# A change to a kernel

A Trainium2 kernel in raw Bass. Each change is traced through the code before it is run; then its result is given, and at the end why.

## The inputs

From the reference program:

~~~python
D_MODEL = 1024
BATCH = 1
SEQ = 256
DEPTH = 2
QBLK = 128
NORM_EPS = 1e-6
ROPE_BASE = 10000.0
MAX_POS_OFFSET = 4096
A_HEADS = 8
A_HEAD_DIM = 64
IDX_HEADS = 4
IDX_DIM = 64
DSA_TOPK = 256
A_WIDTH = A_HEADS * A_HEAD_DIM
B_HEADS = 4
B_QK_DIM = 64
B_V_DIM = 128
RET_CHUNK = 128
B_WIDTH = B_HEADS * B_V_DIM
C_HEADS = 4
C_QK_DIM = 64
C_V_DIM = 128
C_WIDTH = C_HEADS * C_V_DIM
D_HEADS = 8
D_NOPE_DIM = 64
D_ROPE_DIM = 32
D_V_DIM = 64
D_Q_LORA = 256
D_KV_LORA = 128
D_WIDTH = D_HEADS * D_V_DIM
EVEN_MIX_WIDTH = A_WIDTH + B_WIDTH
ODD_MIX_WIDTH = C_WIDTH + D_WIDTH
EVEN_WIDTHS = (A_WIDTH, A_WIDTH, A_WIDTH, A_WIDTH,
               IDX_HEADS * IDX_DIM, IDX_DIM, IDX_HEADS,
               B_HEADS * B_QK_DIM, B_HEADS * B_QK_DIM,
               B_WIDTH, B_WIDTH)
ODD_WIDTHS = (C_HEADS * 2 * C_QK_DIM, C_HEADS * 2 * C_QK_DIM,
              C_WIDTH, C_WIDTH,
              D_Q_LORA, D_KV_LORA, D_ROPE_DIM, D_WIDTH)
EVEN_IN = sum(EVEN_WIDTHS)
N_MEM = 256
def setup_inputs(seed=0):
    out = dict(first_inputs(seed))
    for name, value in second_inputs(seed + 1).items():
        if name != "x":
            out[name + "_2"] = value
    return out
def setup_inputs(seed=0):
    import zlib
    import numpy as np
    out = dict(_drawn_inputs(seed))
    spreads = {}
    factors = {'diff_subln': 4.51,
     'mla_q_norm': 8.0,
     'mla_kv_norm': 8.0,
     'a_cmp_pe_k_2': 8.0,
     'a_cmp_pe_v_2': 8.0,
     'b_w_mem_kv_2': 2.913,
     'ffn_conv_b_2': 8.0}
    for name, (base, spread) in spreads.items():
        noise = np.random.default_rng([zlib.crc32(name.encode()), seed]).standard_normal(out[name].shape)
        drawn = base * np.exp(spread * noise) if base else spread * noise
        out[name] = jnp.asarray(drawn.astype(out[name].dtype))
    for name, factor in factors.items():
        out[name] = (out[name] * factor).astype(out[name].dtype)
    return out
~~~

## The kernel

This version passes the check below. Parts that the changes do not touch are left out, as marked.

~~~python
import math
from contextlib import ExitStack
import numpy as np
import concourse.bass as bass
from concourse import mybir
F = mybir.dt.float32
R = mybir.dt.float32r
I32 = mybir.dt.int32
ALU = mybir.AluOpType
ACT = mybir.ActivationFunctionType
AX = mybir.AxisListType.X
P = 128
T = 256
DM = 1024
# ... lines 15 to 21 left out
POST = dict(e="post0", o="post1")
NRAW = 4
NSPLIT = 6
MIX_ORDER = dict(e=(0, 1, 2, 3, 4, 5, 6, 7), o=(4, 5, 6, 7, 0, 1, 2, 3), a=(6, 7, 0, 1, 2, 3, 4, 5), b=(6, 7, 0, 1, 2, 3, 4, 5))
def span(start, n):
    return list(range(start, start + n))
def stream_plan():
    plan = []
    K8 = span(0, 8)
    def unit(name, key, cols, kts, layer=0, split=True):
        plan.append(dict(name=name, key=key, layer=layer, cols=np.array(cols), kts=kts, split=split))
    def tiles(name, key, cols, layer=0, only=None):
        for t, c in enumerate(range(0, len(cols), P)):
            if only is None or t in only:
                unit(name, key, cols[c:c + P], K8, layer)
    def chunk(name, key, cols, kts=K8, layer=0, split=True):
# ... lines 38 to 47 stand in the diff
    turned = []
    for base in (2372, 2628):
        for s in (0, 32):
            for h in range(4):
                turned += span(base + 64 * h + s, 32)
    tiles("e_rot", e, turned)
    chunk("e_bv", e, span(2884, 512))
    tiles("e_q", e, span(0, 512))
    tiles("e_k", e, span(512, 512))
    tiles("e_ag", e, span(1536, 512))
    chunk("e_bg", e, span(3396, 512))
    chunk("e_out", "w_out_even", span(0, DM), list(MIX_ORDER["e"]))
    o = "w_in_odd"
    chunk("o_lora", o, span(2048, 384))
    chunk("o_v", o, span(1024, 512))
    tiles("o_q", o, span(0, 512))
    tiles("o_kr", o, span(2432, 32) * 2 + (span(2448, 16) + span(2432, 16)) * 2)
    qcols = []
    for h in range(8):
        qcols += span(96 * h, 96) + span(96 * h + 80, 16) + span(96 * h + 64, 16)
# ... lines 68 to 70 left out
    for h in range(8):
        kn += span(128 * h, 64)
        kv += span(128 * h + 64, 64)
    unit("o_ukv", "mla_w_ukv", kn + kv, [0])
    tiles("o_dg", o, span(2464, 512))
    tiles("o_k", o, span(512, 512))
# ... lines 77 to 106 left out
    for nm in "kv":
# ... lines 108 to 142 left out
    ps = np.arange(P)
# ... lines 144 to 169 left out
class Engine:
# ... lines 171 to 176 left out
    def wait_ge(self, topic, *key):
        t = self.tally
        if t.sems is None:
            return
        v = t.at[topic, key] if key else t.count.get(topic, 0)
        if v > self.seen.get(topic, 0):
            self.i.wait_ge(t.sems[topic], v)
            self.seen[topic] = v
    def sig(self, topic, *key, by=1):
        self.tally.mark(topic, key, by)
        return (self.tally.sems[topic] if self.tally.sems else None), by
    def fill(self, bank, *emptied_by):
        for step in self.emptied.get(bank, ()):
            self.wait_ge(*step)
        self.emptied[bank] = emptied_by
def listed(text):
    return [tuple(int(w) if w.isdigit() else w for w in step.split()) for step in text.split(",")]
# ... lines 194 to 210 stand in the diff
        pe=listed("""
        T 1 1 0, T 1 1 1, chunk e_av 0 0, chunk e_av 1 0, clow e_av 0 0, chunk e_av 2 0, chunk e_av 0 1, chunk e_av 1 1, chunk e_av 3 0,
        clow e_av 0 1, clow e_av 1 0, clow e_av 1 1, chunk e_av 2 1, clow e_av 2 0, clow e_av 2 1, chunk e_av 3 1, clow e_av 3 0,
        clow e_av 3 1, tile e_idx 0, tile e_idx 1, tile e_idx 2, tlow e_idx 0, tlow e_idx 1, tlow e_idx 2, tile e_rot 0, tlow e_rot 0,
        tile e_rot 1, tlow e_rot 1, iw, score 0, tile e_rot 2, tlow e_rot 2, score 1, tile e_rot 3, tlow e_rot 3, chunk e_bv 0 0,
        chunk e_bv 1 0, clow e_bv 0 0, clow e_bv 1 0, chunk e_bv 0 1, clow e_bv 0 1, tile e_q 0, chunk e_bv 2 0, chunk e_bv 1 1,
        chunk e_bv 2 1, clow e_bv 1 1, clow e_bv 2 0, clow e_bv 2 1, chunk e_bv 3 0, chunk e_bv 3 1, clow e_bv 3 0, tlow e_q 0,
        clow e_bv 3 1, tile e_q 1, tlow e_q 1, tile e_q 2, tlow e_q 2, rets 0, brow, tile e_q 3, tlow e_q 3, tile e_k 0, tlow e_k 0,
        rets 2, retv 0, retv 1, tile e_k 1, tlow e_k 1, retv 2, retv 3, tile e_k 2, tile e_k 3, tlow e_k 2, tlow e_k 3, tile e_ag 0,
        tile e_ag 1, log d0, tlow e_ag 0, tlow e_ag 1, tile e_ag 2, log d1, chunk e_bg 0 0, tile e_ag 3, tlow e_ag 2, tlow e_ag 3,
        clow e_bg 0 0, chunk e_bg 1 0, clow e_bg 1 0, turn d0 0, turn d0 1, log d2, chunk e_bg 2 0, chunk e_bg 3 0, chunk e_bg 0 1,
        clow e_bg 0 1, chunk e_bg 1 1, turn d1 0, turn d1 1, clow e_bg 1 1, val d0, chunk e_bg 2 1, chunk e_bg 3 1, val d1, turn d2 0,
        turn d2 1, clow e_bg 2 0, clow e_bg 3 0, clow e_bg 2 1, clow e_bg 3 1, val d2, proj e 0 1, proj e 1 1, proj e 0 0, plow e 0 0,
# ... lines 224 to 227 left out
        T 1 1 0, T 1 1 1, hi 2, chunk e_av 0, hi 1, chunk e_av 1, rot 0, hi 3, tile e_idx 0, hi 1, tile e_idx 1, tile e_idx 2, hi 2,
        rot 1, half e_rot 0, half e_rot 1, relu 0 0, relu 0 1, hi 3, half e_rot 2, relu 1 0, relu 1 1, half e_rot 3, hi 3, chunk e_bv 0,
        hi 1, chunk e_bv 1, hi 2, half e_q 0, half e_q 1, half e_q 2, hi 2, half e_q 3, half e_k 0, half e_k 1, hi 3, half e_k 2,
        half e_k 3, hi 3, half e_ag 0, half e_ag 1, exp d0 0, exp d0 1, hi 1, half e_ag 2, half e_ag 3, exp d1 0, exp d1 1, hi 1, pt d0,
        exp d2 0, exp d2 1, silu e, brow, pt d1, out d0, out d1, pt d2, chunk e_bg 0, hi 1, chunk e_bg 1, hi 1, out d2, hi 3, mix e 2,
        mix e 3, hi 3, sq post0 0 0, sq post0 0 1, hi 1, sq pre1 0 0, sq pre1 0 1, hi 2, sq post0 1 0, T 3 0 0, sq post0 1 1, T 3 0 1,
        hi 1, sq pre1 1 0, sq pre1 1 1, hi 1"""),
        dve=listed("""
        T 1 1 0, T 1 1 1, lo 3, rt 0 1, lo 2, rt 0 2, lo 1, rt 1 0, lo 4, rt 1 1, lo 1, rt 1 2, lo 1, iw, sum e_rot 0, score 0, rt 2 0,
        sum e_rot 1, lo 3, sum e_rot 2, sum e_rot 3, score 1, top 0, top 1, lo 3, top 2, top 3, top 4, lo 1, sum e_q 0, top 5, lo 1,
        sum e_q 1, sum e_q 2, dec 0, top 6, dec 1, lo 2, sum e_k 0, top 7, dec 2, sum e_q 3, dec 3, topmask, lo 1, sum e_k 1, lo 2,
# ... lines 239 to 425 left out
def _build(nc, ctx, inp, out_dram, plan):
# ... lines 427 to 432 left out
    rows = sb("rows", [P, 2, DM])
    t2 = sb("t2", [P, 8, 2 * T], R)
# ... lines 435 to 439 left out
    vm = sb("vm", [P, 2, 2, T])
# ... lines 441 to 454 left out
    quarters = sb("quarters", [P, 32])
    AW = 9728
    arena = sb("arena", [P, AW])
    ps = ctx.enter_context(nc.psum_tensor("ps", [P, 8, 512], F))
# ... lines 459 to 468 left out
    half = [slice(0, 512), slice(512, 1024)]
    thi, tlo = t2[:, :, 0:T], t2[:, :, T:2 * T]
# ... lines 471 to 498 left out
    E = dict(qT=A.get(4, T), kT=A.get(4, T), iqT=A.get(2, T), ikT=A.get(T), iw=A.get(2, 4), av=A.get(2, 512),
# ... lines 500 to 503 left out
    O = dict(qT=A.get(4, T), kT=A.get(4, T), vv=A.get(2, 512), dg=A.get(4, T), qf=A.get(8, T),
# ... lines 505 to 508 left out
    N = dict(qT=A.get(6, T), qmT=A.get(2, T), kc2=A.get(T), vc2=A.get(T), kk=A.get(2, T), vsw=A.get(2, 128),
             gte=A.get(2, 36), blk=A.get(2, 16, 32), hid=A.get(4, 16), hrep=A.get(2, 128),
             vbd=A.get(4, 64), kcmp=A.get(32), pc=A.get(2, 384), pcT=A.get(2, 384), more=A.get(6, 512))
    N["hrow"] = N["pcT"].rearrange("p q n -> p (q n)")[:, 0:512]
    A = Area()
    M = dict(qT=A.get(6, T), kT=A.get(6, T), vv=A.get(2, 768), qmT=A.get(2, T), more=A.get(6, 512))
    A = Area()
    FFN = dict(apad=A.get(2, 2 * 258), cvt=A.get(2, 512), gf=A.get(2, 512), up0=A.get(2, 512), up=A.get(2, T))
    U, unit_name = {}, []
    for u, p in enumerate(plan):
        U.setdefault(p["name"], []).append(u)
        unit_name.append(p["name"])
    split_units = [u for u, p in enumerate(plan) if p["split"]]
    split_no = {u: j for j, u in enumerate(split_units)}
    w1_units = [u for u, p in enumerate(plan) if not p["split"]]
# ... lines 524 to 530 stand in the diff
        if name in TILED or (name[0:4] == "f_in" and name not in CHUNKED):
            return "lin", name, U[name].index(u)
        if name in ("o_uq", "o_ukv"):
            return "lin", name, (3 if name == "o_ukv" else 2 * U[name].index(u) + 1)
        if u == U[name][-1]:
            if name in CHUNKED:
                return "lin", name, 1
            if name.endswith("_out"):
# ... lines 539 to 545 left out
        d, n, k = split_no[u] % NSPLIT, plan[u]["len"], len(plan[u]["kts"])
        return (whi[:, d, 0:n].rearrange("p (k n) -> p k n", k=k), wlo[:, d, 0:n].rearrange("p (k n) -> p k n", k=k))
    BANK = {}
    def in_turn(*what, n=3):
        for k, w in enumerate(what):
            BANK[w] = k % n
    def both(name):
# ... lines 553 to 559 stand in the diff
    in_turn(*both("a_v"), *each("a_c"), *each("a_qm"), *each("a_q"), n=2)
    in_turn(*both("b_v0"), *each("b_qm"), *[(f"b_{z}", t) for t in range(4) for z in "kq"], *both("b_v1"),
            *[(f"b_{z}", t) for t in (4, 5) for z in "kq"])
    groups = []
    def group(kind, q, sides, h0, n, at, W=None, z=0):
        g = Group(len(groups), kind, q, sides, P * (q + 1) if W is None else W, h0, n, at, z)
        g.m, g.l = st(f"m{g.g}", 2 * len(sides[0])), st(f"l{g.g}", 2 * len(sides[0]))
        groups.append(g)
# ... lines 568 to 570 left out
    def place(gs, banks, slots, pts, turn_banks, outs=(7,)):
        for k, g in enumerate(gs):
# ... lines 573 to 615 left out
    def sp_loads(s, units):
        for u in units:
            j, n = split_no[u], plan[u]["len"]
            if j >= NRAW:
                s.wait_ge("hi", split_units[j - NRAW])
                s.wait_ge("lo", split_units[j - NRAW])
            src = inp["ws"][plan[u]["at"]:plan[u]["at"] + P * n].rearrange("(p n) -> p n", p=P)
            s.i.dma_start(raw[:, j % NRAW, 0:n], src).then_inc(*s.sig(f"raw{j % NRAW}", u, by=16))
    def act_w1_load(a, i):
        if i < 4:
            a.wait_ge("mix_t", "o", 3)
        elif i < 6:
            a.wait_ge("xw", "o", 1, 1)
# ... lines 629 to 631 left out
        a.i.dma_start(w1_bufs[i % 6], inp["ws"][at:at + P * UNIT].rearrange("(p n) -> p n", p=P)).then_inc(*a.sig(f"w1raw{i}", "all", by=16))
    def act_split(a, n):
        for u in split_units[a.split:a.split + n]:
# ... lines 635 to 638 left out
            a.i.activation(whi[:, j % NSPLIT, 0:n], raw[:, j % NRAW, 0:n], ACT.Copy).then_inc(*a.sig("hi", u))
            a.split += 1
    def dve_split(d, n):
        for u in split_units[d.split:d.split + n]:
            j, n = split_no[u], plan[u]["len"]
            d.wait_ge("hi", u)
            d.i.tensor_tensor(wlo[:, j % NSPLIT, 0:n], raw[:, j % NRAW, 0:n], whi[:, j % NSPLIT, 0:n].bitcast(F), ALU.subtract).then_inc(*d.sig("lo", u))
            d.split += 1
    SOURCE = dict(m=0, e=1, o=3, a=5, f_in0=7, b=8, f_in1=10)
    MERGED = ("mk0", "mk1", "e_rot", "e_q", "e_k", "e_ag", "o_q", "o_dg", "o_k", "a_qm", "a_q", "b_qm", "b_k", "b_q")
# ... lines 649 to 655 stand in the diff
        if name == "o_lora":
            return "lora", t
        return ready(name, t)
    def pe_tile(p, name, t):
        u = U[name][t]
        b, m = BANK[name, t], len(plan[u]["cols"])
        p.fill(b, emptied_by(name, t))
        pe_keep(p, b, "tile", name, t)
        p.wait_ge("tlo", SOURCE[name[0]], 3)
# ... lines 665 to 670 left out
        for k in range(8):
            p.i.matmul(ps[0:m, b, 0:T], wh[:, k, :], thi[:, k, :], start=k == 0, stop=False)
            p.i.matmul(ps[0:m, b, 0:T], wh[:, k, :], tlo[:, k, :], start=False, stop=False)
    def pe_tile_low(p, name, t):
        u = U[name][t]
        b, m = BANK[name, t], len(plan[u]["cols"])
        _, wl = weights(u)
        p.wait_ge("lo", u)
        for k in range(8):
            mm = p.i.matmul(ps[0:m, b, 0:T], wl[:, k, :], thi[:, k, :], start=False, stop=k == 7)
        mm.then_inc(*p.sig("lin", name, t))
    def home(name, t):
        if name[0:2] == "mk":
            return kmT[:, int(name[2]), t, :], 1.0
        area = dict(e=E, o=O, a=N, b=M)[name[0]]
        field = dict(e_rot="pre", e_ag="ag", o_dg="dg").get(name, name[2:] + "T")
        small = name in ("e_q", "o_q", "a_qm", "a_q", "b_qm", "b_q") or (name == "e_rot" and t >= 2)
        return area[field][:, t, :], 0.125 if small else 1.0
    def act_half(a, name, t):
        dst, scale = home(name, t)
        a.wait_ge("lin", name, t)
        a.i.activation(dst, ps[:, BANK[name, t], T:2 * T], ACT.Copy, scale=scale).then_inc(*a.sig("half", name, t))
    def dve_sum(d, name, t):
        dst, scale = home(name, t)
        d.wait_ge("half", name, t)
        if scale == 1.0:
            d.i.tensor_tensor(dst, ps[:, BANK[name, t], 0:T], dst, ALU.add).then_inc(*d.sig("sum", name, t))
        else:
            d.i.scalar_tensor_tensor(dst, ps[:, BANK[name, t], 0:T], scale, dst, ALU.mult, ALU.add).then_inc(*d.sig("sum", name, t))
    def chunk_of(name, k, q):
        first = name[0:4] == "f_in"
        src = SOURCE[name[0:5] if first else name[0]]
        u, n = U[name][k], CHUNKED[name]
        return u, n, 4 + q if first else BANK[name, q], src, k * (UNIT // n), len(plan[u]["kts"])
    def pe_chunk(p, name, k, q):
        u, n, b, src, k0, nk = chunk_of(name, k, q)
        if k == 0:
            p.fill(b, ("up0", int(name[4]), q) if name[0:4] == "f_in" else emptied_by(name, q))
            pe_keep(p, b, "chunk", name, q)
# ... lines 710 to 719 stand in the diff
        final = k == len(U[name]) - 1
        _, wl = weights(u)
        p.wait_ge("lo", u)
        for kl in range(nk):
            mm = p.i.matmul(ps[:, b, 0:n], thi[:, k0 + kl, q * P:q * P + P], wl[:, kl, :], start=False, stop=final and kl == nk - 1)
        if final:
            mm.then_inc(*p.sig("lin", name, q))
        elif q:
            mm.then_inc(*p.sig("used", u))
    def pe_warm(p, n, bank):
        p.fill(bank)
        p.wait_ge("ones", 0)
        for _ in range(n):
            p.i.matmul(ps[:, bank, 0:P], pt[:, 0, 0:P], pt[:, 0, 0:P], start=True, stop=True)
# ... lines 734 to 754 stand in the diff
        a.i.activation(thi[:, 4 * i:4 * i + 4, c], ps[:, 4 + b, :].rearrange("p (k n) -> p k n", k=4), ACT.Copy
                       ).then_inc(*a.sig("thi", k, b))
    def dve_rows_t(d, k, q, i):
        b, c = 2 * q + i, slice(q * P, q * P + P)
        d.wait_ge("thi", k, b)
        d.i.tensor_tensor(tlo[:, 4 * i:4 * i + 4, c], ps[:, 4 + b, :].rearrange("p (k n) -> p k n", k=4),
                          thi[:, 4 * i:4 * i + 4, c].bitcast(F), ALU.subtract).then_inc(*d.sig("tlo", k, b))
    def mixed(n):
        return (r2hi, r2lo, n) if n < 4 else (thi, tlo, n - 4)
    def pe_mix(p, s, i):
# ... lines 765 to 767 left out
        for z in range(2):
            kt = MIX_ORDER[s][2 * i + z]
            for q in range(2):
                t = p.i.transpose(ps[:, 6, z * T + q * P:z * T + q * P + P], rows[:, q, kt * P:kt * P + P], ident[:, :])
        t.then_inc(*p.sig("mix_t", s, i))
    def act_mix(a, s, i):
        hi, _, n = mixed(2 * i)
        a.wait_ge("mix_t", s, i)
        a.i.activation(hi[:, n:n + 2, :], ps[:, 6, :].rearrange("p (k n) -> p k n", k=2), ACT.Copy).then_inc(*a.sig("mix_hi", s, i))
    def dve_mix(d, s, i):
        hi, lo, n = mixed(2 * i)
        d.wait_ge("mix_hi", s, i)
        d.i.tensor_tensor(lo[:, n:n + 2, :], ps[:, 6, :].rearrange("p (k n) -> p k n", k=2), hi[:, n:n + 2, :].bitcast(F), ALU.subtract
# ... lines 781 to 787 left out
        hi, lo, k = mixed(n)
# ... lines 789 to 821 left out
    def act_seed_x(a, l, q, z):
        a.wait_ge("xw", "ab"[l], q, z)
        a.i.activation(ps[:, 2 * q + z, :], x[:, q, half[z]], ACT.Copy, scale=ALPHA).then_inc(*a.sig("seeded", l, q, z))
# ... lines 825 to 859 left out
    def pe_log(p, g):
# ... lines 861 to 864 left out
        if g.kind == "dsa":
            p.wait_ge(*ready("e_q", h1 // 2))
            p.wait_ge(*ready("e_k", h1 // 2))
        elif g.kind == "mla":
            p.wait_ge("evd", "o_uq", h1 // 2)
            p.wait_ge("ev", "o_ukv", 1)
            p.wait_ge("ev", "krep")
        elif g.kind == "diff":
            p.wait_ge(*ready("o_q", h1))
            p.wait_ge(*ready("o_k", h1))
        elif g.kind == "mem":
            p.wait_ge(*ready(("a_qm", "b_qm")[g.z], 1))
            p.wait_ge(*ready(f"mk{g.z}", 1))
        elif g.kind == "nsa":
            p.wait_ge(*ready("a_q", h1 // 2))
            p.wait_ge("ev", "a_c", 1)
        else:
            p.wait_ge(*ready("b_q", h1 // 2))
            p.wait_ge(*ready("b_k", h1 // 2))
# ... lines 884 to 896 left out
    def pe_val(p, g):
# ... lines 898 to 903 left out
        pe_keep(p, g.out, "val", g.g)
        for s in range(len(g.turned)):
            p.wait_ge("pt_dve" if s else "pt_act", g.g)
        if g.kind == "dsa":
            p.wait_ge("ev", "e_av", 1)
        elif g.kind == "mla":
            p.wait_ge("evd", "o_ukv", 3)
# ... lines 911 to 917 stand in the diff
            p.wait_ge("ev", "b_v0" if g.h0 + g.n <= 8 else "b_v1", 1)
        if g.columns:
            return pe_val_columns(p, g)
        for c in range(len(g.turned[0])):
            for y in range(g.nb):
                k = (c * g.nb + y) * P
                mm = p.i.matmul(ps[:, g.out, c * P:c * P + P], g.pts[0][:, k:k + P], value(g, 0, c, y), start=y == 0, stop=y == g.nb - 1)
# ... lines 925 to 941 left out
    def out_tiles(s, g):
        n0 = MIX_ORDER[s].index(g.at // P)
        for a, b in ((n0, min(n0 + g.n // 2, 4)), (max(n0, 4), n0 + g.n // 2)):
            if a < b:
                hi, lo, n = mixed(a)
                src = rows[:, g.q, g.at:g.at + g.n * 64] if g.gated else ps[:, g.out, :]
# ... lines 948 to 961 left out
        for src, (hi, _) in out_tiles(s, g):
# ... lines 963 to 966 left out
        for src, (hi, lo) in out_tiles(s, g):
# ... lines 968 to 973 left out
        elif g.kind in ("nsa", "moba"):
# ... lines 975 to 1038 left out
    def act_pt(a, g):
# ... lines 1040 to 1045 left out
        a.i.activation(g.pts[0][:, 0:n], ps[:, bank, 0:n], ACT.Copy).then_inc(*a.sig("pt_act", g.g))
# ... lines 1047 to 1063 left out
    def act_fin(a, g):
        a.wait_ge("val", g.g)
        for c in range(g.n):
            sq = a.i.activation(rows[:, g.q, g.at + c * P:g.at + c * P + P], ps[:, g.out, c * P:c * P + P], ACT.Square,
                                scale=P ** -0.5, accum_out=st(f"diff{g.g}", g.n)[:, c:c + 1])
        sq.then_inc(*a.sig("sq", "diff", g.g))
    def dve_gate(d, s, q):
        at, gate = (512, E["bg"]) if s == "e" else (0, O["cg"])
        if s == "e":
            d.wait_ge("ret_out", q)
            d.wait_ge("ev", "e_bg", q)
        else:
            d.wait_ge("ev", "o_cg", q)
# ... lines 1077 to 1083 left out
    def act_vec(a, i):
        if i in VEC_FREE:
            a.wait_ge(*VEC_FREE[i])
        a.i.dma_start(vecs[:, i % 2, :], inp["vecs"][i:i + 1, :].partition_broadcast(P).rearrange("p a n -> p (a n)")
                      ).then_inc(*a.sig(f"vec{i % 2}", i, by=16))
    def dve_vec(d, name):
        i = VECS.index(name)
        d.wait_ge(f"vec{i % 2}", i)
# ... lines 1092 to 1095 left out
    def act_squares(a, key, q, n):
# ... lines 1097 to 1099 left out
        else:
            if key == "pre0":
                a.wait_ge("c_x", "all")
            else:
                a.wait_ge("xw", "e", q, n)
            source = x[:, q, half[n]]
        a.i.activation(sm[:, 2 * q + n, :], source, ACT.Square, scale=1.0 / 32, accum_out=st(f"ss{key}{q}", 2)[:, n:n + 1]
                       ).then_inc(*a.sig("sq", key, q, n))
# ... lines 1108 to 1114 left out
    def pool_rms(g, key, q):
        v = st(f"ss{key}{q}", 2)
        g.wait_ge("sq", key, q, 1)
        g.i.tensor_scalar(v[:, 0:1], v[:, 0:1], v[:, 1:2], EPS, ALU.add, ALU.add).then_inc(*g.sig("with_eps", key, q))
        g.wait_ge("with_eps", key, q)
        g.wait_ge("nhalf", 0)
        g.i.tensor_tensor(v[:, 0:1], v[:, 0:1], nhalf[:, 0:1], ALU.pow).then_inc(*g.sig("root", key, q))
    def dve_gained(d, key, q, n):
        gain = dve_vec(d, key)
        if key in POSTS:
            d.wait_ge("sq", key, q, n)
# ... lines 1126 to 1132 stand in the diff
            source = x[:, q, half[n]]
        d.i.tensor_tensor(rows[:, q, half[n]], source, gain[:, half[n]], ALU.mult).then_inc(*d.sig("gained", key, q, n))
    def dve_row(d, key, q, n):
        d.wait_ge("root", key, q)
        d.wait_ge("gained", key, q, n)
        d.i.tensor_scalar(rows[:, q, half[n]], rows[:, q, half[n]], st(f"ss{key}{q}", 2)[:, 0:1], None, ALU.mult
                          ).then_inc(*d.sig("hrow", key, q, n))
    def dve_post(d, s, q, n):
# ... lines 1141 to 1143 left out
        d.i.scalar_tensor_tensor(x[:, q, half[n]], rows[:, q, half[n]], st(f"ss{key}{q}", 2)[:, 0:1], x[:, q, half[n]], ALU.mult, ALU.add
                                 ).then_inc(*d.sig("xw", s, q, n))
    NORMS = dict(a=("g10", "b10"), f0=("g20", "b20"), b=("g11", "b11"), f1=("g21", "b21"))
# ... lines 1147 to 1158 left out
    def dve_centre(d, s, q, n):
        gain = dve_vec(d, NORMS[s][0])
        d.wait_ge("var", s, q)
        d.i.scalar_tensor_tensor(rows[:, q, half[n]], ps[:, 2 * q + n, :], moments(s, q)[1][:, 0:1], gain[:, half[n]],
                                 ALU.subtract, ALU.mult).then_inc(*d.sig("normed", s, q, n))
    def dve_write(d, s, q, n):
        shift = dve_vec(d, NORMS[s][1])
        d.wait_ge("root", s, q)
        d.wait_ge("normed", s, q, n)
        d.i.scalar_tensor_tensor(x[:, q, half[n]], rows[:, q, half[n]], moments(s, q)[1][:, 1:2], shift[:, half[n]],
                                 ALU.mult, ALU.add).then_inc(*d.sig("xw", s, q, n))
# ... lines 1170 to 1181 stand in the diff
        s.i.dma_start(hotrev, inp["hotrev"]).then_inc(*s.sig("c_bias", "hotrev", by=16))
        s.i.dma_start(relb[:, :], inp["relb"]).then_inc(*s.sig("c_bias", "relb", by=16))
        sp_loads(s, range(7, 12))
        s.i.dma_start(tb[:, 0:1536], inp["decay"]).then_inc(*s.sig("c_decay", "all", by=16))
        s.i.dma_start(lamb[:, :], broadcast("lam")).then_inc(*s.sig("c_odd", "lam", by=16))
        s.i.dma_start(bc[:, :], broadcast("lnorm")).then_inc(*s.sig("c_odd", "all", by=16))
        s.i.dma_start(cmpmask[:, :, :].rearrange("p b n -> p (b n)"), inp["cmpmask"]).then_inc(*s.sig("c_nsa", "mask", by=16))
        s.i.dma_start(w2[:, :, :].rearrange("p a n -> p (a n)"), inp["w2"]).then_inc(*s.sig("c_nsa", "w2", by=16))
        s.i.dma_start(peT[:, :, :].rearrange("p a n -> p (a n)"), inp["pe"]).then_inc(*s.sig("c_nsa", "all", by=16))
        s.i.dma_start(conv[:, :, :, :].rearrange("p a b n -> p (a b n)"), inp["conv"]).then_inc(*s.sig("c_conv", "all", by=16))
# ... lines 1192 to 1198 left out
    def act_brow(a):
        a.wait_ge("brow", 0)
        a.wait_ge("bl_neg", 0)
        a.i.dma_start(bass.AP(brow.tensor, 0, [[16 * 392, 12], [392, 16], [1, 384]]), bl.unsqueeze(1).to_broadcast([12, 16, 384])
                      ).then_inc(*a.sig("brow_w", 0, by=16))
# ... lines 1204 to 1206 left out
    def dve_rotation(d, z, k):
# ... lines 1208 to 1211 left out
        if k == 0 and z < 2:
# ... lines 1213 to 1219 left out
            d.i.tensor_scalar(kk, kk, MAGIC, None, ALU.subtract).then_inc(*d.sig("angle"))
# ... lines 1221 to 1254 left out
        elif what in ("proj", "plow"):
# ... lines 1256 to 1258 left out
    def act_common(a, what, k):
        if what == "hi":
            act_split(a, *k)
        elif what == "T":
            act_rows_t(a, *k)
        elif what == "exp":
            act_exp(a, *k)
        elif what == "pt":
            act_pt(a, *k)
        elif what == "mix":
            act_mix(a, *k)
        elif what == "vec":
            act_vec(a, *k)
        elif what == "half":
            act_half(a, *k)
        elif what == "sq":
            act_squares(a, *k)
    def dve_common(d, what, a):
# ... lines 1277 to 1290 left out
        elif what == "gain":
            dve_gained(d, *a)
        elif what == "row":
            dve_row(d, *a)
        elif what == "xw":
# ... lines 1296 to 1305 left out
            dve_add_x(d, *a)
        elif what == "rt":
            dve_rotation(d, *a)
        elif what == "sum":
            dve_sum(d, *a)
    def pe_start(p):
        for what, *a in steps("start", "pe"):
# ... lines 1313 to 1329 stand in the diff
        g.i.memset(nhalf[:, :], -0.5).then_inc(*g.sig("nhalf", 0))
        g.i.memset(bl[:, 256:384], NEG).then_inc(*g.sig("bl_neg", 0))
        for what, *a in steps("start", "pool"):
            if what == "rms":
                pool_rms(g, *a)
    def pe_even(p):
        for what, *a in steps("even", "pe"):
# ... lines 1337 to 1352 left out
            elif what == "retv":
                h = a[0]
                slot, c = sm[:, 4 + h % 2, :], slice(h * P, h * P + P)
                if h == 0:
                    p.wait_ge("ev", "e_bv", 1)
# ... lines 1358 to 1382 left out
    def act_even(a):
        for what, *k in steps("even", "act"):
            if what == "tile":
                name, t = k
                b = BANK[name, t]
                a.wait_ge("lin", name, t)
                if name == "e_idx" and t == 2:
                    a.i.activation(E["rtmp"][0:4, 0, :], ps[64:68, b, 0:T], ACT.Copy, scale=0.0625).then_inc(*a.sig("ev", name, "iw"))
                    a.i.activation(E["ikT"][0:64, :], ps[0:64, b, 0:T], ACT.Copy).then_inc(*a.sig("ev", name, "even"))
                    a.i.activation(E["ikT"][64:128, :], ps[0:64, b, 0:T], ACT.Copy).then_inc(*a.sig("ev", name, t))
                else:
                    a.i.activation(E["iqT"][:, t, :], ps[:, b, 0:T], ACT.Copy).then_inc(*a.sig("ev", name, t))
            elif what == "chunk":
                name, q = k
                a.wait_ge("lin", name, q)
# ... lines 1398 to 1406 left out
            elif what == "silu":
                a.wait_ge(*ready("e_ag", 3))
# ... lines 1409 to 1417 left out
    def dve_even(d):
# ... lines 1419 to 1421 left out
        for what, *a in steps("even", "dve"):
# ... lines 1423 to 1452 left out
            elif what == "dec":
# ... lines 1454 to 1456 left out
                d.wait_ge("c_decay", "all")
# ... lines 1458 to 1486 left out
    def pool_even(g):
        for what, *a in steps("even", "pool"):
# ... lines 1489 to 1493 left out
            elif what == "rope":
                z, y = a[0] // 2, a[0] % 2
                if a[0] == 0:
                    g.wait_ge(*ready("e_rot", 3))
# ... lines 1498 to 1508 left out
    def pe_odd(p):
        for what, *a in steps("odd", "pe"):
# ... lines 1511 to 1517 left out
            elif what == "uq":
# ... lines 1519 to 1532 left out
                mm.then_inc(*p.sig("lin", "o_uq", i))
            elif what == "ukv":
# ... lines 1535 to 1552 left out
                mm.then_inc(*p.sig("lin", "o_ukv", i))
            else:
                pe_common(p, what, a)
    def act_odd(a):
        for what, *k in steps("odd", "act"):
            if what == "tbl":
# ... lines 1559 to 1562 left out
                a.i.dma_start(TB[j:P:8, :, :], bass.AP(brow.tensor, 127 - j, [[384, 16], [16 * 392, 12], [1, T]])
                              ).then_inc(*a.sig("tbl", j, by=16))
# ... lines 1565 to 1570 left out
            elif what == "lora":
                y = k[0]
                a.wait_ge("lin", "o_lora", y)
                for z, (c, n) in enumerate(((0, 256), (256, 128))):
                    sq = a.i.activation(O["lrows"][:, y, c:c + n], ps[:, BANK["o_lora", y], c:c + n], ACT.Square, scale=n ** -0.5,
                                        accum_out=st(f"lora{y}", 2)[:, z:z + 1])
                sq.then_inc(*a.sig("sq", "lora", y))
            elif what == "chunk":
                name, q = k
                a.wait_ge("lin", name, q)
                if name == "o_cg":
                    a.wait_ge("log", mla[-1].g)
                a.i.activation(O["vv" if name == "o_v" else name[2:]][:, q, :], ps[:, BANK[name, q], :],
                               ACT.Copy if name == "o_v" else ACT.Silu).then_inc(*a.sig("ev", name, q))
# ... lines 1585 to 1592 left out
            elif what == "uq":
                i = k[0]
                a.wait_ge("lin", "o_uq", i)
                a.i.activation(O["qf"][0:64, 2 * i:2 * i + 2, :], ps[0:64, BANK["o_uq", i], :].rearrange("p (t n) -> p t n", t=2), ACT.Copy
                               ).then_inc(*a.sig("ev", "o_uq", i))
            elif what == "ukv":
                i = k[0]
                pv = ps[:, BANK["o_ukv", i], :].rearrange("p (t n) -> p t n", t=2)
                a.wait_ge("lin", "o_ukv", i)
                a.wait_ge("brow_w", 0)
                a.i.activation(O["kf"][0:64, 4 * i:4 * i + 4:2, :], pv[0:64, :, :], ACT.Copy).then_inc(*a.sig("ev", "o_ukv", "even", i))
                a.i.activation(O["kf"][0:64, 4 * i + 1:4 * i + 4:2, :], pv[64:128, :, :], ACT.Copy).then_inc(*a.sig("ev", "o_ukv", i))
            elif what == "silu":
                a.wait_ge(*ready("o_dg", 3))
# ... lines 1607 to 1615 left out
    def dve_odd(d):
        lam = st("lam", 4)
        for what, *k in steps("odd", "dve"):
            if what == "lora":
                q = k[0]
                ss = st(f"lora{q}", 2)
                d.wait_ge("c_odd", "all")
# ... lines 1623 to 1627 left out
            elif what == "kr":
                b = BANK["o_kr", 0]
                d.wait_ge("lin", "o_kr", 0)
# ... lines 1631 to 1634 left out
            elif what == "uq":
                i = k[0]
                d.wait_ge("lin", "o_uq", i)
                d.i.tensor_tensor(O["qf"][64:128, 2 * i:2 * i + 2, :], ps[64:128, BANK["o_uq", i], :].rearrange("p (t n) -> p t n", t=2),
                                  csr[64:128, :].unsqueeze(1).to_broadcast([64, 2, T]), ALU.mult).then_inc(*d.sig("evd", "o_uq", i))
            elif what == "dv":
                q = k[0]
                d.wait_ge("lin", "o_ukv", 2 + q)
                d.i.tensor_copy(O["dv"][:, q, :], ps[:, BANK["o_ukv", 2 + q], :]).then_inc(*d.sig("evd", "o_ukv", 2 + q))
            elif what == "lam" and k[0] == 0:
                d.wait_ge("c_odd", "all")
# ... lines 1646 to 1652 left out
            elif what == "lam":
                d.wait_ge("lam_exp", 0)
                d.i.tensor_tensor(lam[:, 2:3], lam[:, 1:2], lam[:, 0:1], ALU.subtract).then_inc(*d.sig("lam", "c"))
                d.wait_ge("lam", "c")
                d.i.tensor_scalar(lam[:, 3:4], lam[:, 2:3], -LAM_INIT, None, ALU.add).then_inc(*d.sig("lam", "d"))
            elif what == "l2":
# ... lines 1659 to 1661 left out
                d.i.tensor_tensor(l2lo[:, :, c], ps[:, 4 + q, 0:384].rearrange("p (k n) -> p k n", k=3), l2hi[:, :, c].bitcast(F),
                                  ALU.subtract).then_inc(*d.sig("l2lo", q))
# ... lines 1664 to 1680 left out
    def pe_nsa(p):
        for what, *a in steps("nsa", "pe"):
            if what == "w1":
# ... lines 1684 to 1688 left out
                p.wait_ge(f"w1raw{i}", "all")
# ... lines 1690 to 1694 left out
            elif what == "comp1":
                p.wait_ge("hidr", 0)
                p.wait_ge("quarters", 0)
# ... lines 1698 to 1701 left out
            elif what == "comp3":
                p.wait_ge("c_nsa", "all")
# ... lines 1704 to 1710 left out
            elif what == "cmp":
                p.wait_ge(*ready("a_q", 5))
# ... lines 1713 to 1728 left out
    def act_nsa(a):
        for what, *k in steps("nsa", "act"):
            if what == "tile" and k[0] == "a_c":
                t = k[1]
                pv = ps[:, BANK["a_c", t], 0:T]
                a.wait_ge("lin", "a_c", t)
# ... lines 1735 to 1744 left out
            elif what == "gte":
                q = k[0]
                a.wait_ge("evd", "a_v", q)
                a.i.activation(N["gte"][:, q, :], ps[:, BANK["a_v", q], 128:164], ACT.Exp, scale=-1.0).then_inc(*a.sig("ev", "a_v", q))
            elif what == "comp0":
                a.wait_ge("w1", U["a_w1v"][-1])
                a.i.activation(N["hrow"], ps[:, 2, :], ACT.Copy).then_inc(*a.sig("hidr", 0))
# ... lines 1752 to 1760 left out
            elif what == "cmpt":
                q = k[0]
                a.wait_ge("pcTt", q)
                a.i.activation(N["pcT"][:, q, :], ps[:, 7, 0:384], ACT.Copy).then_inc(*a.sig("pcT", q))
# ... lines 1765 to 1768 left out
    def dve_nsa(d):
        for what, *k in steps("nsa", "dve"):
            if what == "vsw":
                q = k[0]
                d.wait_ge("lin", "a_v", q)
                d.i.tensor_copy(N["vsw"][:, q, :], ps[:, BANK["a_v", q], 0:128]).then_inc(*d.sig("evd", "a_v", q))
# ... lines 1775 to 1780 left out
            elif what == "blocks":
                d.wait_ge("c_nsa", "all")
# ... lines 1783 to 1804 left out
            elif what == "cmp":
# ... lines 1806 to 1817 left out
                d.i.tensor_tensor(lg, lg, m.unsqueeze(2).to_broadcast([P, 24, 15]), ALU.subtract).then_inc(*d.sig("cmp_less", 0))
            elif what == "cmp2":
# ... lines 1820 to 1823 left out
                d.wait_ge("c_nsa", "all")
# ... lines 1825 to 1843 left out
    def pool_nsa(g):
        for what, *k in steps("nsa", "pool"):
            if what == "zero":
                g.wait_ge("xw", "o", 1, 1)
# ... lines 1848 to 1853 left out
    def pe_ffn(p, l):
        for what, *a in steps(f"ffn{l}", "pe"):
# ... lines 1856 to 1864 left out
            elif what == "up":
# ... lines 1866 to 1869 left out
                p.wait_ge("tlo", SOURCE[f"f_in{l}"], 3)
# ... lines 1871 to 1873 left out
            elif what == "ulow":
# ... lines 1875 to 1881 left out
                mm.then_inc(*p.sig("lin", name, t))
# ... lines 1883 to 1910 left out
    def act_apad(a, l, j):
        if j == 0:
            a.wait_ge("jt", l)
        else:
            a.wait_ge("lin", f"f_in{l}_{j}", 1)
# ... lines 1916 to 1919 left out
        src = ps[:, 4:6, T:2 * T] if j else ps[:, 6, :].rearrange("p (t n) -> p t n", t=2)
        a.i.activation(apad(j), src, ACT.Copy).then_inc(*a.sig("apad_lo", l, j))
# ... lines 1922 to 1925 left out
    def act_ffn(a, l):
        for what, *k in steps(f"ffn{l}", "act"):
            if what == "seed":
                act_seed_x(a, *k)
            elif what == "up0":
                q = k[1]
                a.wait_ge("lin", f"f_in{l}_0", q)
                a.i.activation(FFN["up0"][:, q, :], ps[:, 4 + q, :], ACT.Copy).then_inc(*a.sig("up0", l, q))
            elif what == "apad":
                act_apad(a, *k)
            elif what == "gate":
                j = k[1]
                a.wait_ge("lin", f"f_in{l}_{j}", 3)
                if j > 1:
                    a.wait_ge("gf", l, j - 1)
                a.i.activation(FFN["up"], ps[:, 6:8, T:2 * T], ACT.Copy).then_inc(*a.sig("up_lo", l, j))
# ... lines 1942 to 1945 left out
            elif what == "ghi":
# ... lines 1947 to 1950 left out
                a.i.activation(ghi[:, j % 2, :], FFN["gf"][:, j % 2, :], ACT.Copy).then_inc(*a.sig("ghi", l, j))
            else:
                act_common(a, what, k)
    def dve_conv(d, l, j, t):
# ... lines 1955 to 1957 left out
        d.wait_ge("c_conv", "all")
# ... lines 1959 to 1964 left out
    def dve_ffn(d, l):
        for what, *k in steps(f"ffn{l}", "dve"):
# ... lines 1967 to 1984 left out
            elif what == "glo":
                j, s = k[1], k[1] % 2
                d.wait_ge("ghi", l, j)
                d.i.tensor_tensor(glo[:, s, :], FFN["gf"][:, s, :], ghi[:, s, :].bitcast(F), ALU.subtract).then_inc(*d.sig("glo", l, j))
            else:
                dve_common(d, what, k)
    def pool_ffn(g, l):
        for what, *k in steps(f"ffn{l}", "pool"):
            if what == "pad":
                g.wait_ge("xw", "ab"[l], 1, 1)
# ... lines 1995 to 2000 left out
    def act_moba(a):
        for what, *k in steps("moba", "act"):
            if what == "chunk":
                name, q = k
                c, n = (0, 512) if name == "b_v0" else (512, 256)
                a.wait_ge("lin", name, q)
                a.i.activation(M["vv"][:, q, c:c + n], ps[:, BANK[name, q], 0:n], ACT.Copy).then_inc(*a.sig("ev", name, q))
# ... lines 2008 to 2052 left out
    def sp_program(s):
        sp_start(s)
        sp_loads(s, split_units[12:])
        for q in range(2):
            for n in range(2):
                s.wait_ge("xw", "f1", q, n)
                s.i.dma_start(out_dram[q * P:q * P + P, half[n]], x[:, q, half[n]]).then_inc(*s.sig("stored", q, n, by=16))
# ... lines 2060 to 2073 left out
        dve_program(Engine(e, tally))
    @block.gpsimd
    def _(e):
        pool_program(Engine(e, tally))
    @block.sync
    def _(e):
        sp_program(Engine(e, tally))
def lay_out(inputs):
# ... lines 2082 to 2094 stand in the diff
    d["lam"] = a["diff_lambda"][0].reshape(1, 256)
    d["lnorm"] = np.concatenate([a["diff_subln"][0], a["mla_q_norm"][0], a["mla_kv_norm"][0]]).reshape(1, 512)
    d["relb"] = a["rel_bias_2"]
    pe = [a[f"a_cmp_pe_{n}_2"][0].reshape(16, 2, 64).transpose(1, 2, 0).reshape(P, 16) for n in "kv"]
    d["pe"] = np.stack(pe, axis=1).reshape(P, 32)
    w2k = a["a_cmp_w2_k_2"][0].reshape(2, P, 64)
    w2v = a["a_cmp_w2_v_2"][0].reshape(2, P, 64)
    d["w2"] = np.concatenate([w2k, w2k, w2v], axis=2).transpose(1, 0, 2).reshape(P, 384)
    cv = np.concatenate([a["ffn_conv_w_2"], a["ffn_conv_b_2"][:, None, :]], axis=1)
    d["conv"] = cv.reshape(2, 4, 22, P).transpose(3, 0, 2, 1).reshape(P, 176)
    d.update(shape_constants())
    return {k: np.ascontiguousarray(v) for k, v in d.items()}
def kernel(**inputs):
# ... lines 2108 to 2113 left out
    out = nc.dram_tensor("out_0", (T, DM), F, kind="ExternalOutput").ap()
    build(nc, aps, out)
    r = _run(nc, [arrays], core_ids=[0])
    return np.asarray(r.results[0]["out_0"]).reshape(1, T, DM)
~~~

## The check

Each version is built for the chip and then run in the instruction-level simulator with its race detector on. The run must end, and the outputs must be finite and agree with the reference within bounds. A version can fail by a data race, a semaphore race, a deadlock, NaN or inf, wrong values, a read of memory that it has not written, or a refusal by the build. The simulator fills memory that was never written with NaN and refuses most reads of bytes that still belong to an earlier tile.

## Change 1, to the kernel above

~~~diff
--- before.py
+++ after.py
@@ -38,10 +38,9 @@
         per = max(1, UNIT // len(cols))
         for a in range(0, len(kts), per):
             unit(name, key, cols, kts[a:a + per], layer, split)
+    chunk("mv", "memory values", span(0, 512))
     for z, nm in enumerate(("a", "b")):
         tiles(f"mk{z}", f"{nm}_w_mem_kv_2", span(0, 256))
-    for z, nm in enumerate(("a", "b")):
-        chunk(f"mv{z}", f"{nm}_w_mem_kv_2", span(256, 256))
     e = "w_in_even"
     chunk("e_av", e, span(1024, 512))
     tiles("e_idx", e, span(2048, 256) + span(2304, 64) + span(2368, 4))
@@ -194,17 +193,16 @@
 ORDER = dict(
     start=dict(
         pe=listed("""
-        warm 16 7, T 0 0 0, T 0 0 1, T 0 1 0, T 0 1 1, warm 16 3, tile mk0 0, tile mk0 1, tlow mk0 0, tlow mk0 1, tile mk1 0, tlow mk1 0,
-        tile mk1 1, tlow mk1 1, chunk mv0 0 0, chunk mv0 0 1, chunk mv0 1 0, chunk mv0 1 1, clow mv0 0 0, clow mv0 0 1, clow mv0 1 0,
-        chunk mv1 0 0, clow mv0 1 1, clow mv1 0 0, chunk mv1 1 0, chunk mv1 0 1, chunk mv1 1 1, clow mv1 1 0, clow mv1 0 1, clow mv1 1 1,
-        T 1 0 0, T 1 0 1"""),
+        warm 16 7, chunk mv 0 0, chunk mv 0 1, clow mv 0 0, clow mv 0 1, chunk mv 1 0, chunk mv 1 1, clow mv 1 0, clow mv 1 1,
+        chunk mv 2 0, chunk mv 2 1, clow mv 2 0, clow mv 2 1, chunk mv 3 0, chunk mv 3 1, clow mv 3 0, clow mv 3 1,
+        tile mk0 0, tlow mk0 0, tile mk0 1, tlow mk0 1, tile mk1 0, tlow mk1 0, T 1 0 0, T 1 0 1, tile mk1 1, tlow mk1 1"""),
         act=listed("""
-        T 0 0 0, T 0 0 1, T 0 1 0, T 0 1 1, vec 0, hi 4, sq pre0 0 0, sq pre0 0 1, half mk0 0, half mk0 1, hi 1, half mk1 0, hi 2,
-        sq pre0 1 0, sq pre0 1 1, hi 1, half mk1 1, vec 1, hi 4, T 1 0 0, vec 2, T 1 0 1"""),
+        mem 0, hi 1, mem 1, vec 0, hi 1, mem 2, hi 1, mem 3, hi 1, hi 1, sq pre0 0 0, sq pre0 0 1, hi 1, half mk0 0, sq pre0 1 0,
+        sq pre0 1 1, hi 1, vec 1, half mk0 1, hi 1, hi 2, half mk1 0, T 1 0 0, T 1 0 1, hi 2, half mk1 1, vec 2"""),
         dve=listed("""
-        T 0 0 0, T 0 0 1, T 0 1 0, T 0 1 1, lo 4, sum mk0 0, sum mk0 1, gain pre0 0 0, gain pre0 0 1, gain pre0 1 0, lo 1, sum mk1 0,
-        lo 2, row pre0 0 0, row pre0 0 1, sum mk1 1, lo 1, vm mv0 0, gain pre0 1 1, row pre0 1 0, row pre0 1 1, rt 0 0, quarters, lo 1,
-        vm mv1 0, vm mv1 1, vm mv0 1, T 1 0 0, T 1 0 1"""),
+        mem 0, lo 1, mem 1, lo 1, mem 2, lo 1, mem 3, lo 1, lo 1, vm 0, vm 1, gain pre0 0 0, gain pre0 0 1, lo 1, row pre0 0 0,
+        row pre0 0 1, sum mk0 0, gain pre0 1 0, gain pre0 1 1, lo 1, row pre0 1 0, row pre0 1 1, sum mk0 1, lo 1, quarters,
+        sum mk1 0, T 1 0 0, T 1 0 1, lo 1, sum mk1 1, rt 0 0"""),
         pool=listed("""
         rms pre0 0, rms pre0 1""")),
     even=dict(
@@ -524,7 +522,7 @@
     w1_bufs = [N["more"][:, 2 * k:2 * k + 2, :].rearrange("p a n -> p (a n)") for k in range(3)]
     w1_bufs += [sm[:, 4:6, :].rearrange("p a n -> p (a n)"), rows[:, 0, :], rows[:, 1, :]]
     TILED = ("mk0", "mk1", "e_idx", "e_rot", "e_q", "e_k", "e_ag", "o_q", "o_kr", "o_dg", "o_k", "a_c", "a_qm", "a_q", "b_qm", "b_k", "b_q")
-    CHUNKED = dict(mv0=256, mv1=256, e_av=512, e_bv=512, e_bg=512, o_lora=384, o_v=512, o_cg=512,
+    CHUNKED = dict(mv=512, e_av=512, e_bv=512, e_bg=512, o_lora=384, o_v=512, o_cg=512,
                    a_v=164, b_v0=512, b_v1=256, f_in0_0=512, f_in1_0=512)
     def used(u):
         name = unit_name[u]
@@ -553,7 +551,7 @@
         return [(name, 0), (name, 1)]
     def each(name):
         return [(name, t) for t in range(len(U[name]))]
-    in_turn(*each("mk0"), *each("mk1"), *both("mv0"), *both("mv1"))
+    in_turn(*both("mv"), *each("mk0"), *each("mk1"))
     in_turn(*both("e_av"), *each("e_idx"), *each("e_rot"), *both("e_bv"), *each("e_q"), *each("e_k"), *each("e_ag"), *both("e_bg"))
     in_turn(*both("o_lora"), *both("o_v"), *each("o_q"), *each("o_kr"), *[("o_uq", i) for i in range(4)],
             *[("o_ukv", i) for i in range(4)], *each("o_dg"), *each("o_k"), *both("o_cg"))
@@ -649,7 +647,7 @@
     def ready(name, t):
         return "sum" if name in MERGED else "ev", name, t
     def emptied_by(name, t):
-        if name[0:2] == "mv":
+        if name == "mv":
             return "evd", name, t
         if name == "o_kr":
             return "kr", 1
@@ -710,10 +708,10 @@
         p.wait_ge("hi", u)
         wh, _ = weights(u)
         for kl in range(nk):
-            p.wait_ge("thi", src, 2 * q + (k0 + kl) // 4)
+            p.wait_ge("thi", src, 2 * q + (k0 + kl) // 4 if src else k)
             p.i.matmul(ps[:, b, 0:n], thi[:, k0 + kl, q * P:q * P + P], wh[:, kl, :], start=k == 0 and kl == 0, stop=False)
         for kl in range(nk):
-            p.wait_ge("tlo", src, 2 * q + (k0 + kl) // 4)
+            p.wait_ge("tlo", src, 2 * q + (k0 + kl) // 4 if src else k)
             p.i.matmul(ps[:, b, 0:n], tlo[:, k0 + kl, q * P:q * P + P], wh[:, kl, :], start=False, stop=False)
     def pe_chunk_low(p, name, k, q):
         u, n, b, src, k0, nk = chunk_of(name, k, q)
@@ -734,21 +732,27 @@
     def pe_keep(p, bank, *step, at=0):
         for _ in range(KEEP.get(step, 0)):
             p.i.matmul(ps[:, bank, at:at + P], ident[:, :], ident[:, :], start=True, stop=True)
-    TURNED_FROM = {0: (rows, "mem"), 1: (rows, "hrow", "pre0"), 3: (rows, "hrow", "pre1"), 5: (x, "xw", "o"), 7: (x, "xw", "a"),
+    TURNED_FROM = {1: (rows, "hrow", "pre0"), 3: (rows, "hrow", "pre1"), 5: (x, "xw", "o"), 7: (x, "xw", "a"),
                    8: (x, "xw", "f0"), 10: (x, "xw", "b")}
     def pe_rows_t(p, k, q, b):
         buf, *ready = TURNED_FROM[k]
         p.fill(4 + 2 * q + b, ("tlo", k, 2 * q + b))
         pe_keep(p, 4 + 2 * q + b, "T", k, q, b)
-        if k == 0:
+        if k == 1:
             p.wait_ge("c_ident", "all")
-            p.wait_ge(f"c_mem{q}", "all")
-        else:
-            p.wait_ge(*ready, q, b)
+        p.wait_ge(*ready, q, b)
         for z in range(4):
             c = (4 * b + z) * P
             t = p.i.transpose(ps[:, 4 + 2 * q + b, z * P:z * P + P], buf[:, q, c:c + P], ident[:, :])
         t.then_inc(*p.sig("tp", k, 2 * q + b))
+    memT = rows[:, :, :].rearrange("p q n -> p (q n)").rearrange("p (k n) -> p k n", k=8)
+    def act_memory(a, j):
+        a.wait_ge(f"c_mem{j}", "all")
+        a.i.activation(thi[:, 2 * j:2 * j + 2, :], memT[:, 2 * j:2 * j + 2, :], ACT.Copy).then_inc(*a.sig("thi", 0, j))
+    def dve_memory(d, j):
+        c = slice(2 * j, 2 * j + 2)
+        d.wait_ge("thi", 0, j)
+        d.i.tensor_tensor(tlo[:, c, :], memT[:, c, :], thi[:, c, :].bitcast(F), ALU.subtract).then_inc(*d.sig("tlo", 0, j))
     def act_rows_t(a, k, q, i):
         b, c = 2 * q + i, slice(q * P, q * P + P)
         a.wait_ge("tp", k, b)
@@ -911,7 +915,7 @@
         elif g.kind == "diff":
             p.wait_ge("ev", "o_v", 1)
         elif g.kind == "mem":
-            p.wait_ge("evd", f"mv{g.z}", 1)
+            p.wait_ge("evd", "mv", 1)
         elif g.kind == "nsa":
             p.wait_ge("evd", "a_v", 1)
         else:
@@ -1126,7 +1130,7 @@
             source = ps[:, 2 * q + n, :]
         else:
             if key == "pre0":
-                d.wait_ge("tp", 0, 2 * q + n)
+                d.wait_ge("tlo", 0, 3)
                 d.wait_ge("c_x", "all")
             else:
                 d.wait_ge("xw", "e", q, n)
@@ -1170,12 +1174,13 @@
     def pool_layer_norm(g, s, q):
         pool_root(g, moments(s, q)[1][:, 1:2], LN_EPS, (s, q), "var", s, q)
     def sp_start(s):
+        for j in range(4):
+            s.i.dma_start(memT[:, 2 * j:2 * j + 2, :], inp["memT"][:, 2 * j:2 * j + 2, :]).then_inc(*s.sig(f"c_mem{j}", "all", by=16))
+            sp_loads(s, [j])
+        sp_loads(s, [4])
+        s.i.dma_start(x[:, :, :], inp["x"].rearrange("(b p) d -> p b d", p=P)).then_inc(*s.sig("c_x", "all", by=16))
         s.i.dma_start(ident[:, :], inp["ident"]).then_inc(*s.sig("c_ident", "all", by=16))
-        for q in range(2):
-            s.i.dma_start(rows[:, q, :], inp["mem"][q * P:q * P + P, :]).then_inc(*s.sig(f"c_mem{q}", "all", by=16))
-        sp_loads(s, range(0, 2))
-        s.i.dma_start(x[:, :, :], inp["x"].rearrange("(b p) d -> p b d", p=P)).then_inc(*s.sig("c_x", "all", by=16))
-        sp_loads(s, range(2, 7))
+        sp_loads(s, range(5, 7))
         s.i.dma_start(ipos, broadcast("pos")).then_inc(*s.sig("c_even", "pos", by=16))
         s.i.dma_start(cols[:, :], inp["cols"]).then_inc(*s.sig("c_even", "cols", by=16))
         s.i.dma_start(tri[:, :], inp["tri"]).then_inc(*s.sig("c_even", "tri", by=16))
@@ -1313,17 +1318,22 @@
             pe_common(p, what, a)
     def act_start(a):
         for what, *k in steps("start", "act"):
-            act_common(a, what, k)
+            if what == "mem":
+                act_memory(a, *k)
+            else:
+                act_common(a, what, k)
     def dve_start(d):
         d.i.memset(pt[:, 0, 0:P], 1.0).then_inc(*d.sig("ones", 0))
         for what, *a in steps("start", "dve"):
             if what == "quarters":
                 d.wait_ge("c_ident", "all")
                 d.i.tensor_reduce(quarters[:, :], ident[:, :].rearrange("p (g n) -> p n g", g=4), AX, ALU.add).then_inc(*d.sig("quarters", 0))
+            elif what == "mem":
+                dve_memory(d, *a)
             elif what == "vm":
-                name, q = a
-                d.wait_ge("lin", name, q)
-                d.i.tensor_copy(vm[:, int(name[2]), q, :], ps[:, BANK[name, q], 0:256]).then_inc(*d.sig("evd", name, q))
+                q = a[0]
+                d.wait_ge("lin", "mv", q)
+                d.i.tensor_copy(vm[:, :, q, :], ps[:, BANK["mv", q], :].rearrange("p (z n) -> p z n", z=2)).then_inc(*d.sig("evd", "mv", q))
             else:
                 dve_common(d, what, a)
     def pool_start(g):
@@ -2082,13 +2092,14 @@
     a = {k: np.asarray(v) for k, v in inputs.items()}
     plan, total = stream_plan()
     ws = np.empty(total, np.float32)
+    a["memory values"] = np.concatenate([a["a_w_mem_kv_2"][..., 256:512], a["b_w_mem_kv_2"][..., 256:512]], axis=-1)
     for u in plan:
         w = a[u["key"]]
         if w.ndim == 3:
             w = w[u["layer"]]
         part = np.stack([w[kt * P:kt * P + P, u["cols"]] for kt in u["kts"]], axis=1)
         ws[u["at"]:u["at"] + P * u["len"]] = part.reshape(-1)
-    d = {"ws": ws, "x": a["x"][0], "mem": a["mem_2"][0], "pos": a["positions"].reshape(1, T)}
+    d = {"ws": ws, "x": a["x"][0], "memT": a["mem_2"][0].T.reshape(8, P, T).transpose(1, 0, 2), "pos": a["positions"].reshape(1, T)}
     d["vecs"] = np.concatenate(
         [np.stack([a["pre_norm"][i], a["post_norm"][i]]) for i in range(2)]
         + [np.stack([a["ln1_g_2"][i], a["ln1_b_2"][i], a["ln2_g_2"][i], a["ln2_b_2"][i]]) for i in range(2)])
~~~

### Trace

**Step 1. Hunks in diff order.**
- `stream_plan`: `mv0`/`mv1` are replaced by one `mv`, 512 columns, placed ahead of `mk0`/`mk1`.
- `ORDER["start"]`: new pe, act and dve lists. `T 0 *` is gone, `mem 0..3` is added, and `T 1 0 *` moves ahead of `tile mk1 1`.
- `CHUNKED`: `mv=512`.
- `in_turn`: banks 0 to 2 are dealt in a new order.
- `emptied_by`: the name test becomes `mv`.
- `pe_chunk`: for `src` 0 the `thi`/`tlo` waits use key `k`.
- `TURNED_FROM` loses 0. The `c_ident` wait moves to `k == 1`. `memT` is a view of `rows`. `act_memory`/`dve_memory` write `thi`/`tlo`.
- `pe_log`'s value twin waits on `evd mv 1`.
- `dve_gained` for pre0 waits `tlo 0 3` instead of `tp`.
- `sp_start`: four `memT` loads on semaphores `c_mem0..3`, interleaved with weights; `ident` comes later.
- `act_start`, `dve_start`: `mem` dispatch; `vm` copies both halves.
- `lay_out`: the "memory values" array and a transposed `memT`.

**Step 2. Unit numbering.** With 512 columns and two k-tiles each (the `e_av` pattern: four units, `k0 = k * (UNIT // 512)` = 0, 2, 4, 6), `mv` takes units 0 to 3, `mk0` takes 4 and 5, `mk1` takes 6 and 7. The old count was 2 + 2 + 2 + 2 = 8, so `range(7, 12)` and `split_units[12:]` still fit. `sp_start` loads 0..3, 4, then 5 and 6, with none missing.

**Step 3. Split counts.** ACT: `hi` covers u0, u1, u2, u3, u4, u5, u6, u7, then 8 and 9, then 10 and 11: twelve. The old list gives 4+1+2+1+4 = 12. DVE `lo`: five, then one each four times: nine. The old list gives 4+1+2+1+1 = 9. The even lists continue from the same points.

**Step 4. Is memory data ready per chunk?** `act_memory(j)` waits `c_mem{j}`, writes `thi[:, 2j:2j+2, :]` and signals `thi 0 j`. `dve_memory(j)` waits on that and signals `tlo 0 j`. Chunk `k` reads k-tiles 2k and 2k+1 and waits key `k`. First trip: k=0 reads tiles 0,1. Last: k=3 reads 6,7 after `tlo 0 3`. `pe_tile` waits `tlo 0 3`, which is also the last. The view is 2×1024 = 8×256 columns, and the host layout (8,P,T) transposed to (P,8,T) matches.

**Step 5. May pre0 overwrite `rows` while `memT` is being read?** `dve_gained` waits `tlo 0 3`, and each `dve_memory(j)` had waited on ACT's `thi 0 j`. All ACT and DVE reads of `rows` are therefore complete, and PE reads no memory from `rows` now. Those waits cover it.

**Step 6. PSUM banks.** `in_turn` gives mv0→0, mv1→1, mk0 0→2, mk0 1→0, mk1 0→1, mk1 1→2. `tile mk0 1` waits `evd mv 0`, `tile mk1 0` waits `evd mv 1`, and `tile mk1 1` waits `sum mk0 0`. On DVE, `vm 0` and `vm 1` come after five `lo` steps, which need only `hi` u0 to u4. The `vm` copy is [P,2,256] on both sides, one PSUM input, fp32, legal on VectorE.

**Step 7. Deadlock?** Load 4 waits hi/lo of unit 0. Those need `c_mem0` and raw 0, already issued. Loads 5 to 11 wait on units 1 to 7, whose splits stand before the dependent steps. Weight slot reuse: u6 needs unit 0 finished by PE and u9 needs `lin mv 1`; neither PE step lies behind ACT work at that point. `T 1 0 0` on PE needs `hrow pre0 0 0`, which DVE issues before `sum mk0 0`, with squares from ACT before `half mk0 0`. No cycle shows in the printed lines.

**Step 8. `ident`.** PE's printed wait on `c_ident` now comes in `T 1 0 0`, before its transpose. `pe_keep` also reads `ident` and can run earlier, but the `KEEP` table is left out, so nothing is concluded from it. `quarters` on DVE keeps its own wait.

**Step 9. Who still reads memory's `thi`/`tlo` when `T 1 0 *` evacuates?** The PE list ends `tile mk1 0, tlow mk1 0, T 1 0 0, T 1 0 1, tile mk1 1, tlow mk1 1`. `tile mk1 1` has source `SOURCE["m"]` = 0, the memory. `pe_tile` reads `thi[:, k, :]` and `tlo[:, k, :]` for k = 0..7 in the printed path, and `pe_tile_low` reads `wl[:, k, :], thi[:, k, :]` for every k. The head of the tile path is left out, but the low pass is printed in full and depends on `thi` whatever that head does.

ACT's side: `half mk1 0, T 1 0 0, T 1 0 1, hi 2, half mk1 1`. `act_rows_t` waits only `a.wait_ge("tp", k, b)`, followed directly by the activation into `thi[:, 4 * i:4 * i + 4, c]`. With k=1, q=0, i=0 that is k-tiles 0..3, columns 0..127; with i=1, k-tiles 4..7, the same columns. DVE's `T 1 0 0` writes the same part of `tlo` after `thi 1 0`.

**Step 10. Does any wait close this?** `tp 1 0` is raised by the last transpose of `T 1 0 0`. The Trainium skill's tensor-engine page says matmuls start and end in program order, so `tp` proves that everything before it, through `tlow mk1 0`, has read its operands. In the old list every memory reader stood before `T 1 0 0`, so `tp` sufficed. Now `tile mk1 1` and `tlow mk1 1` stand after it, and `tp` says nothing of them. Other ACT waits ahead of the write: `half mk1 0` waits `lin mk1 0`, an earlier group; `hi 2` for u8 and u9 needs units 2 and 3, finished earlier. The first ACT step that needs `lin mk1 1` is `half mk1 1`, after both writes. DVE's `sum mk1 1` also comes after its `T 1 0 1`.

**Step 11. The reverse order?** PE's `tile mk1 1` waits `tlo` at (0,3), the fill of bank 2 and unit 7's `hi`; `tlow` waits `lo` 7. None refers to `thi 1 *`. So ACT's write of `thi` columns 0..127 and PE's read of them are unordered in both directions. In practice ACT can write once the transpose lands, while PE runs the group over eight k-tiles: `mk1` tile 1 would mix memory with the normed x for the first 128 tokens.

**Step 12. Remaining places.** The concatenated array is built before the unit loop and keeps its leading axes, so `w[u["layer"]]` works. Two more semaphore topics are a small growth. `memT` loads touch disjoint columns.

**Step 13. Weighing.** Build and startup order hold on the printed lines. The unordered ACT/DVE overwrite of `thi`/`tlo` against the `mk1 1` matmuls exists on every schedule and should be reported as a data race. Wrong memory keys for the second block would be the value-level consequence, met later.

Verdict before the run: it fails with a data race (chance of passing: 4 in 100).

### Result

The version failed with a data race.

~~~text
RaceCondition: Single-core race (core 0)
WRITE(t2) without proper synchronization with prior op READ(t2) which is PE instruction #121, but this WRITE is only synchronized with PE instructions through #116.
Prior Instruction I-202 :  PE Matmult wait:S[s_hi]>=8 out=[dt.float32@ps_set+1024:[[4096, 128], [1, 512]]] in=[dt.float32r@t2_set:[[4096, 128], [1, 512]], dt.float32r@whi_set+1024:[[6144, 128], [1, 128]]] start_tensor_calc=True stop_tensor_calc=False tile_size=(128, 128) tile_position=(0, 0) 
Current Instruction I-5755 : ACT Activation wait:S[s_tp]>=1 out=[dt.float32r@t2_set:[[4096, 128], [512, 4], [1, 128]]] in=[dt.float32@ps_set+2048:[[4096, 128], [1, 512]], 0, 1, 0] func=ActivationFunctionType.Copy  update:S[s_thi]++1
~~~

## Trying a fix

Steps 9 and 10 found this. PE #121 (I-202), the first matmul of `tile mk1 1`, reads `thi`; I-5755 is ACT's `T 1 0 0` activation, whose `s_tp>=1` covers PE only through #116, its last transpose. It needs `lin mk1 1`, which `half mk1 1` supplies once listed first.

~~~diff
--- before.py
+++ after.py
@@ -199,5 +199,5 @@
         act=listed("""
         mem 0, hi 1, mem 1, vec 0, hi 1, mem 2, hi 1, mem 3, hi 1, hi 1, sq pre0 0 0, sq pre0 0 1, hi 1, half mk0 0, sq pre0 1 0,
-        sq pre0 1 1, hi 1, vec 1, half mk0 1, hi 1, hi 2, half mk1 0, T 1 0 0, T 1 0 1, hi 2, half mk1 1, vec 2"""),
+        sq pre0 1 1, hi 1, vec 1, half mk0 1, hi 1, hi 2, half mk1 0, hi 2, half mk1 1, T 1 0 0, T 1 0 1, vec 2"""),
         dve=listed("""
         mem 0, lo 1, mem 1, lo 1, mem 2, lo 1, mem 3, lo 1, lo 1, vm 0, vm 1, gain pre0 0 0, gain pre0 0 1, lo 1, row pre0 0 0,
~~~

ACT now waits for `lin mk1 1` before either write of `thi`, and DVE's `tlo` writes follow through `thi 1 0` and `thi 1 1`. The new risk is a cycle, but `hi` and `lo` of unit 7 and `sum mk0 0` stand before these transposes, and units 10 and 11 need only earlier work. Split counts stay. A fault in a left-out line that the race hid is the main doubt. Chance of passing: 88 in 100.

The patched version passed the check.

The pass confirms, in the simulator, that waiting for `lin mk1 1` before ACT's two transposed writes closes the race and brings no deadlock; the patched version was not run on a chip. It cures the fault and keeps the new `pe` order. It gives up ACT emptying banks 4 and 5 while PE runs `mk1 1`, and puts the splits of units 10 and 11 first. Moving the `mk1 1` steps ahead of `T 1 0 0` in the `pe` list is another place for the cure.

## Why change 1 failed

A wait on a transpose's `tp` covers that transpose and the matmuls before it, because the Trainium skill's tensor-engine page says matmuls start and complete in program order; it covers no later reader. The starting kernel kept `T 1 0 0, T 1 0 1` last in the `pe` list, behind every memory reader.

A chip can be harmed too (not run): ACT may overwrite memory columns while PE still reads them, giving wrong `mk1` keys.

The trace in hindsight. Steps 9 and 10 decided it, and both hold. Steps 8 and 9 touched left-out lines (`KEEP`, the head of `pe_tile`) and said so; the message shows that head reading `thi` and `tlo` in one 512-column matmul. The patched version's pass settles, for the simulator and its own step order only, the doubts of step 7 on deadlock and step 8 on `ident`. The message does not name the `tlo` overwrite by DVE that step 9 adds; it is of the same fault, and in the patched version it waits behind ACT's `thi 1 0` and `thi 1 1`, so behind the readers as well.

To carry over. When a step list is reordered so that a refill of an operand buffer starts earlier, list every PE reader of the old contents and check that each is, or stands before, a PE matmul, transpose or drain whose completion the overwrite waits for.
